# A change to a kernel

A Trainium2 kernel in Tile for eight cores. Each change is traced through the code before it is run; then its result is given, and at the end why.

## The inputs

From the reference program:

~~~python
D_MODEL = 1024
BATCH = 1
SEQ = 1024
DEPTH = 1
GDN_HEADS = 4
GDN_DK = 128
GDN_DV = 128
GDN_CONV = 4
GDN_CHUNK = 64
HG_HEADS = 4
HG_DF = 128
HG_DI = 128
HG_CHUNK = 16
N_BRANCH = 2
NORM_EPS = 1e-6
GDN_QK = GDN_HEADS * GDN_DK
GDN_V = GDN_HEADS * GDN_DV
HG_F = HG_HEADS * HG_DF
HG_I = HG_HEADS * HG_DI
SPLIT_SIZES = [2 * GDN_QK + GDN_V,
               GDN_HEADS,
               GDN_HEADS,
               GDN_V,
               HG_F,
               HG_F,
               HG_I,
               HG_I,
               N_BRANCH * D_MODEL]
IN_COLS = sum(SPLIT_SIZES)
SPLIT_IDX = [int(v) for v in np.cumsum(SPLIT_SIZES)[:-1]]
kernel_name = "hybrid_gdn_hgrn2_gated_merge"
_drawn_inputs = setup_float32
def setup_float32(seed: int = 0) -> dict:
    key = jax.random.key(0)
    ks = jax.random.split(key, 12)
    f32 = jnp.float32
    x = jax.random.normal(ks[0], (BATCH, SEQ, D_MODEL), f32)
    norm_w = 1.0 + 0.02 * jax.random.normal(ks[1], (DEPTH, D_MODEL), f32)
    w_in = jax.random.normal(ks[2], (DEPTH, D_MODEL, IN_COLS), f32) * D_MODEL ** -0.5
    conv_w = jax.random.normal(ks[3], (DEPTH, GDN_CONV, 2 * GDN_QK + GDN_V), f32) * GDN_CONV ** -0.5
    a_log = jnp.log(jax.random.uniform(ks[4], (DEPTH, GDN_HEADS), f32, 1.0, 16.0))
    dt = jnp.exp(jax.random.uniform(ks[5], (DEPTH, GDN_HEADS), f32, np.log(1e-3), np.log(1e-1)))
    dt_bias = dt + jnp.log(-jnp.expm1(-dt))
    gdn_norm_w = 1.0 + 0.02 * jax.random.normal(ks[6], (DEPTH, GDN_DV), f32)
    hg_lb_logits = 0.1 * jax.random.normal(ks[7], (DEPTH, HG_F), f32)
    hg_norm_w = 1.0 + 0.02 * jax.random.normal(ks[8], (DEPTH, HG_DI), f32)
    w_branch = jax.random.normal(ks[9], (DEPTH, N_BRANCH, GDN_V, D_MODEL), f32) * GDN_V ** -0.5
    w_out = jax.random.normal(ks[10], (DEPTH, D_MODEL, D_MODEL), f32) * D_MODEL ** -0.5
    final_norm_w = 1.0 + 0.02 * jax.random.normal(ks[11], (D_MODEL,), f32)
    return {"x": x, "norm_w": norm_w, "w_in": w_in, "conv_w": conv_w, "a_log": a_log,
            "dt_bias": dt_bias, "gdn_norm_w": gdn_norm_w, "hg_lb_logits": hg_lb_logits,
            "hg_norm_w": hg_norm_w, "w_branch": w_branch, "w_out": w_out,
            "final_norm_w": final_norm_w}
def setup_float32(seed=0):
    import zlib
    import numpy as np
    out = dict(_drawn_inputs(seed))
    spreads = {}
    factors = {'norm_w': 3.095, 'gdn_norm_w': 8.0, 'hg_norm_w': 8.0, 'final_norm_w': 2.827}
    for name, (base, spread) in spreads.items():
        noise = np.random.default_rng([zlib.crc32(name.encode()), seed]).standard_normal(out[name].shape)
        drawn = base * np.exp(spread * noise) if base else spread * noise
        out[name] = __import__('jax').numpy.asarray(drawn.astype(out[name].dtype))
    for name, factor in factors.items():
        out[name] = (out[name] * factor).astype(out[name].dtype)
    return out
def setup_inputs():
    return {k: jnp.asarray(v).astype(jnp.bfloat16) for k, v in setup_float32(0).items()}
~~~

## The kernel

This version passes the check below. Parts that the changes do not touch are left out, as marked.

~~~python
import numpy as np
import ml_dtypes
import concourse.bass as bass
from concourse import mybir
from concourse.replica_groups import PhysicalAddress, crosses_d2d, dma_engine_bitmask_d2d, get_dma_mask_from_physical, logical_to_physical_core_id
AF = mybir.ActivationFunctionType
ALU = mybir.AluOpType
AX = mybir.AxisListType
BF = mybir.dt.bfloat16
F32 = mybir.dt.float32
U16 = mybir.dt.uint16
GROUP = [list(range(8))]
EPS = 1e-6
LEVELS = (1, 2, 4, 8, 16, 32, 64)
def input_shard_spec():
    return {
        "x": (None, "hbm", None),
        "a_log": (None, ("core_a", "core_b")),
        "dt_bias": (None, ("core_a", "core_b")),
    }
def _consts():
    r = np.arange(128)
    j, i = r[:, None], r[None, :]
    ident = (j == i).astype(np.float32)
    U = (j <= i).astype(np.float32)
    SU = (j > i).astype(np.float32)
    LM = []
# ... lines 28 to 42 left out
def kernel(tc, ins, outs):
# ... lines 44 to 52 left out
    with tc.sbuf_pool(name="sb", bufs=1) as sb, tc.psum_pool(name="ps", bufs=1) as pp:
        def after(inst, *deps):
            for d in deps:
                tc.add_manual_dep(inst.ins, d.ins.name, mybir.DependencyInfo(mybir.DependencyClass.NoSync, mybir.DependencyReason.DATA), reason="order")
            return inst
        def tap(name, tag, dt=F32):
            return pp.tile([128, 512 if dt == F32 else 1024], dt, name=name, tag=tag, bufs=2)
        idt = sb.tile([128, 256], BF, name="idt")
# ... lines 61 to 63 left out
        xta = sb.tile([128, 4, 1024], BF, name="xta", tag="xA")
        xt = [xta[:, t, :] for t in range(4)]
        xhl = sb.tile([32, 128], BF, name="xhl")
        nrows = sb.tile([8, 128], BF, name="nrows")
        rows = sb.tile([12, 128], BF, name="rows")
        pc = sb.tile([128, 16], F32, name="pct")
        W12 = sb.tile([128, 8, 392], BF, name="W12", tag="wB")
        W1, W2 = W12[:, :, 8:136], W12[:, :, 136:392]
        WAB = W12[:, :, 0:8]
# ... lines 73 to 82 left out
        alog = sb.tile([128, 1], BF, name="alog")
        dtb = sb.tile([128, 1], BF, name="dtb")
        nc.gpsimd.dma_start(out=alog[:], in_=ins["a_log"][:, :].to_broadcast([128, 1]))
        nc.gpsimd.dma_start(out=dtb[:], in_=ins["dt_bias"][:, :].to_broadcast([128, 1]))
        cf = sb.tile([128, cf_np.shape[1]], F32, name="cft")
        h_s = pid_s // 2
        WCa = sb.tile([128, 5, 8, 128], BF, name="WCa", tag="wA")
        WC = {nm: WCa[:, i, :, :] for i, nm in enumerate("kqvhf")}
        def wload(dst, off):
            nc.sync.dma_start(out=dst, in_=wv[:, :, bass.ds(h_s * 128 + off, 128)])
# ... lines 93 to 98 left out
        evh = sb.tile([32, 8, 128], BF, name="evh", tag="ev1")
# ... lines 100 to 104 left out
        rows2 = sb.tile([2, 128], BF, name="rows2")
# ... lines 106 to 109 left out
        HS = cf[0:32, 512:516]
# ... lines 111 to 113 left out
        cb = sb.tile([128, cb_np.shape[1] - 256], BF, name="cbt")
        nc.sync.dma_start(out=cb[:], in_=cb_d[:, 256:])
        LM = [cb[:, l * 128:128 + l * 128] for l in range(8)]
# ... lines 117 to 120 left out
        WG = sb.tile([128, 8, 2048], BF, name="WG")
        for k in range(8):
            nc.sync.dma_start(out=WG[:, k, :], in_=wv[:, k, 4104:6152])
        WB = sb.tile([128, 8, 1024], BF, name="WB")
# ... lines 125 to 127 left out
        xo = sb.tile([128, 1024], BF, name="xo")
        nc.sync.dma_start(out=xo[:], in_=x[bass.ds(h_s * 128, 128), :])
        fnw = sb.tile([128, 1024], BF, name="fnw")
        nc.sync.dma_start(out=fnw[:], in_=ins["final_norm_w"][:].rearrange("(o d) -> o d", o=1).to_broadcast([128, 1024]))
        WOh = []
        for k in range(2):
            WOh.append(sb.tile([128, 4, 1024], BF, name=f"WO{k}", tag="w" + "AB"[k]))
            nc.sync.dma_start(out=WOh[k][:],
                              in_=ins["w_out"][0].rearrange("(k p) e -> p k e", p=128)[:, k * 4:k * 4 + 4, :])
        mhalf = sb.tile([128, 16], F32, name="mhalf")
        nc.gpsimd.memset(mhalf[:, 0:8], -0.5)
        nc.gpsimd.memset(mhalf[:, 8:16], 0.5)
        zb = sb.tile([128, 128], BF, name="zb")
        nc.vector.memset(zb[:], 0.0)
        wz = sb.tile([128, 512], BF, name="wz")
        nc.vector.memset(wz[:], 0.0)
        send = sb.tile([128, 2, 4, 2, 128], BF, name="send")
        nc.vector.memset(send[:], 0.0)
        ssx = sb.tile([128, 8], F32, name="ssx")
        nc.vector.memset(ssx[:], 1.0)
        epst = sb.tile([128, 1], F32, name="epst")
        nc.vector.memset(epst[:], EPS)
        oneb = sb.tile([128, 1], BF, name="oneb")
        nc.vector.memset(oneb[:], 1.0)
        junk = sb.tile([128, 512], BF, name="junk")
        pid_i = nc.vector.memset(junk[:, bass.ds(pid_v // 2, 1)], 0.0)
        def rsqrt(dst, src, n, scale, eps):
            tmp = sb.tile([128, 16], F32, name=f"rs{n}_{dst.tensor.name}")
            nc.gpsimd.tensor_scalar(out=tmp[:, 0:n], in0=src, scalar1=scale, scalar2=eps, op0=ALU.mult, op1=ALU.add)
            nc.gpsimd.tensor_tensor(out=dst, in0=tmp[:, 0:n], in1=mhalf[:, 0:n], op=ALU.pow)
        xnT = sb.tile([128, 8, 516], BF, name="xnT")
        scr = sb.tile([128, 2, 1024], BF, name="scr", tag="xB")
        nw = sb.tile([128, 8], F32, name="nw")
        lnx = sb.tile([128, 8], F32, name="lnx")
        rsx = sb.tile([128, 8], F32, name="rsx")
# ... lines 163 to 167 left out
        for t in range(4):
# ... lines 169 to 172 left out
            if t == 3:
                rpw = tap("rpw", "g", BF)
                nc.tensor.transpose(rpw[:, 0:12], rows[:], ident[0:12, 0:12])
                rw = sb.tile([128, 12], F32, name="rw")
# ... lines 177 to 196 left out
        dg = sb.tile([128, 12, 128], BF, name="dg")
# ... lines 198 to 205 left out
        ssh = sb.tile([32, 1], F32, name="ssh")
        sh_i = nc.vector.scalar_tensor_tensor(out=scr[0:32, 1, 0:128], in0=xh, scalar=1.0, in1=xh, op0=ALU.mult, op1=ALU.mult, accum_out=ssh[:])
        rrow = sb.tile([128, 516], F32, name="rrow")
# ... lines 209 to 214 left out
        hi = sb.tile([128, 4, 128], BF, name="hi")
        hqT = sb.tile([128, 512], BF, name="hqT")
        zz = sb.tile([128, 4, 256], BF, name="zz")
        SEG = {"q": 0, "k": 1, "v": 2}
        def proj_c(nm):
            pm = tap(f"pm{nm}", "h")
            ph = tap(f"ph{nm}", "f")
            for k in range(8):
                pc_m[nm, k] = nc.tensor.matmul(pm[:], lhsT=WC[nm][:, k, :], rhs=xnT[:, k, 4:516], start=(k == 0), stop=(k == 7))
            for k in range(8):
                nc.tensor.matmul(ph[:, 0:4], lhsT=WC[nm][:, k, :], rhs=xnT[:, k, 0:4], start=(k == 0), stop=(k == 7))
            pcs = sb.tile([128, 516], BF, name=f"pc{nm}", tag="pcs", bufs=3)
            after(nc.vector.tensor_tensor(out=pcs[:, 0:4], in0=ph[:, 0:4], in1=rrow[:, 0:4], op=ALU.mult), vz_i)
            pi_ = nc.vector.tensor_tensor(out=pcs[:, 4:516], in0=pm[:], in1=rrow[:, 4:516], op=ALU.mult)
            after(pi_, vz_i)
            pcs_[nm] = pcs
        cv_m, pc_m = {}, {}
        def conv(nm):
            cv = tap(f"cv{nm}", "f")
            for tp_ in range(4):
                m_ = nc.tensor.matmul(cv[:], lhsT=dg[:, tp_ * 3 + SEG[nm], :], rhs=pcs_[nm][:, 1 + tp_:513 + tp_], start=(tp_ == 0), stop=(tp_ == 3))
                if tp_ == 0:
                    cv_first[nm] = m_
                cv_m[nm, tp_] = m_
            chT[nm] = sb.tile([128, 512], BF, name=f"{nm}T")
            return after(nc.scalar.activation(out=chT[nm][:], in_=cv[:], func=AF.Silu), pre18)
        pm = tap("pmk", "h")
        for lo in (0, 128, 256, 384):
            for k in range(8):
                m_ = nc.tensor.matmul(pm[:, lo:lo + 128], lhsT=WC["k"][:, k, :], rhs=xnT[:, k, 4 + lo:132 + lo], start=(k == 0), stop=(k == 7))
                if lo == 384 and k == 0:
                    after(m_, pka_i, hp_i)
                if lo == 384 and k == 4:
                    for t in range(4):
                        prr_i = after(nc.tensor.transpose(prr[:, t * 128:(t + 1) * 128], rsx[:, t:t + 1].to_broadcast([128, 128]), IDf), m_)
                    prh = tap("prh", "g")
                    prh_i = after(nc.tensor.matmul(prh[:, 0:4], lhsT=ssh[:].to_broadcast([32, 128]), rhs=HS, start=True, stop=True), prr_i)
                if lo == 384 and k == 5:
                    after(m_, prh_i)
            pka_i = m_
        rr_i = nc.vector.tensor_copy(rrow[:, 4:516], prr[:])
        after(nc.scalar.activation(out=lnx[:, 4:8], in_=prh[:, 0:4], func=AF.Ln, scale=1.0 / 1024, bias=epst[:]), rsx_i)
# ... lines 257 to 261 left out
        pcs = sb.tile([128, 516], BF, name="pck", tag="pcs", bufs=3)
        pcs_["k"] = pcs
        pck_i = nc.vector.tensor_tensor(out=pcs[:, 4:516], in0=pm[:], in1=rrow[:, 4:516], op=ALU.mult)
        after(nc.vector.tensor_tensor(out=pcs[:, 0:4], in0=ph[:, 0:4], in1=rrow[:, 0:4], op=ALU.mult), pck_i)
        ab2 = sb.tile([128, 4, 2], F32, name="ab2")
# ... lines 267 to 269 left out
        ua = sb.tile([128, 4], F32, name="ua")
        nc.vector.tensor_scalar(out=ua[:], in0=ab2[:, :, 0], scalar1=dtb[:], scalar2=None, op0=ALU.add)
        na = sb.tile([128, 4], F32, name="na")
        nc.vector.scalar_tensor_tensor(out=na[:], in0=ua[:], scalar=-1.0, in1=ua[:], op0=ALU.mult, op1=ALU.min)
        ea = sb.tile([128, 1], F32, name="ea")
        ea_i = after(nc.scalar.activation(out=ea[:], in_=alog[:], func=AF.Exp), rsx_i)
        e4 = sb.tile([128, 4], F32, name="e4")
        nc.scalar.activation(out=e4[:], in_=na[:], func=AF.Exp)
        l4 = sb.tile([128, 4], F32, name="l4")
        l4_i = nc.scalar.activation(out=l4[:], in_=e4[:], func=AF.Ln, bias=1.0)
        bb = sb.tile([128, 4], F32, name="bb")
        nc.vector.tensor_scalar(out=bb[:], in0=ab2[:, :, 1], scalar1=-1.0, scalar2=80.0, op0=ALU.mult, op1=ALU.min)
        be = sb.tile([128, 4], F32, name="be")
        be_i = nc.scalar.activation(out=be[:], in_=bb[:], func=AF.Exp)
        pre0 = after(nc.scalar.preload_act_table_set("exp_and_others"), l4_i, be_i, ea_i, rsh_i)
        nbe = sb.tile([128, 4], F32, name="nbe")
        nc.vector.tensor_scalar(out=nbe[:], in0=be[:], scalar1=-1.0, scalar2=-1.0, op0=ALU.mult, op1=ALU.add)
        sp = sb.tile([128, 4], F32, name="sp")
        nc.vector.scalar_tensor_tensor(out=sp[:], in0=ua[:], scalar=0.0, in1=l4[:], op0=ALU.max, op1=ALU.add)
        g = sb.tile([128, 4], F32, name="g")
# ... lines 290 to 292 left out
        gs = sb.tile([128, 4, 128], F32, name="gs", tag="f5", bufs=4)
# ... lines 294 to 301 left out
        thk = sb.tile([128, 512], BF, name="thk", tag="f5", bufs=4)
        thk_i = after(nc.scalar.activation(out=thk[:], in_=cvk[:], func=AF.Tanh, scale=0.5), pre0)
        kT = sb.tile([128, 512], BF, name="kT")
        kT_i = nc.vector.scalar_tensor_tensor(out=kT[:], in0=thk[:], scalar=1.0, in1=cvk[:], op0=ALU.add, op1=ALU.mult)
        E = sb.tile([128, 4, 128], BF, name="E")
# ... lines 307 to 311 left out
        sq = sb.tile([128, 2, 512], BF, name="sq", tag="f5", bufs=4)
        sq_i = nc.vector.tensor_tensor(out=sq[:, 0, :], in0=kT[:], in1=kT[:], op=ALU.mult)
        pss = tap("pss", "g")
        for t in range(4):
            pss_last = nc.tensor.matmul(pss[:, t:t + 1], lhsT=sq[:, 0, t * 128:(t + 1) * 128], rhs=oneb[:], start=True, stop=True)
        pss_i = pss_last
        pg = tap("pg", "i")
        pg0_i = after(nc.tensor.matmul(pg[:, 0:4], lhsT=Uf, rhs=g[:], start=True, stop=True), pss_last)
        pg1_i = nc.tensor.matmul(pg[:, 4:8], lhsT=SUf, rhs=g[:], start=True, stop=True)
        pg_i = nc.tensor.matmul(pg[:, 8:12], lhsT=ONEf, rhs=g[:], start=True, stop=True)
        eg = sb.tile([128, 12], F32, name="eg")
        eg_i = after(nc.scalar.activation(out=eg[:], in_=pg[:, 0:12], func=AF.Exp), pre0)
        pre18 = after(nc.scalar.preload_act_table_set("silu_and_others"), E_i, thk_i, eg_i)
        ss = sb.tile([128, 8], F32, name="ss")
        ccd = sb.tile([128, 4], F32, name="ccd")
        nc.vector.scalar_tensor_tensor(out=ccd[:], in0=pss[:, 0:4], scalar=4.0 * EPS, in1=nbe[:], op0=ALU.add, op1=ALU.mult)
        ncc = sb.tile([128, 4], F32, name="ncc")
        ncc_i = nc.vector.reciprocal(ncc[:], ccd[:])
        cc = sb.tile([128, 4], F32, name="cc")
        N = sb.tile([128, 4, 128], BF, name="N")
        VZ = sb.tile([128, 4, 2, 128], BF, name="VZ")
        V0 = sb.tile([128, 4, 128], BF, name="V0")
        m4 = lambda m: m.unsqueeze(1).to_broadcast([128, 4, 128])
        m2 = lambda m: m.unsqueeze(1).to_broadcast([128, 2, 128])
        NL = [None] + [sb.tile([128, 4, 128], BF, name=f"NL{l}") for l in range(1, 7)]
        X1 = sb.tile([128, 4, 128], BF, name="X1")
        p24 = []
        for hh in range(2):
            p2 = tap(f"p2_{hh}", "i")
            p24.append(p2[:].rearrange("p (t g c) -> p t g c", t=2, g=2))
        for hh in range(2):
            hs = slice(2 * hh, 2 * hh + 2)
            for t in (2 * hh, 2 * hh + 1):
                n_i = nc.vector.scalar_tensor_tensor(out=N[:, t, :], in0=pKK[:, t * 128:(t + 1) * 128], scalar=ncc[:, t:t + 1], in1=E[:, t, :], op0=ALU.mult, op1=ALU.mult)
            nc.vector.tensor_tensor(out=V0[:, hs, :], in0=N[:, hs, :], in1=m2(LM[0]), op=ALU.mult)
            vz_i = nc.vector.tensor_tensor(out=V0[:, hs, :], in0=V0[:, hs, :], in1=m2(ident), op=ALU.add)
            if hh == 0:
                vz0_i = vz_i
            else:
                n3_i = n_i
            first = None
            for t2 in range(2):
                m_ = nc.tensor.matmul(p24[hh][:, t2, 1, :], lhsT=V0[:, 2 * hh + t2, :], rhs=ident, start=(first is None), stop=False, skip_group_check=True)
                if first is None:
                    first = m_
                else:
                    after(m_, first)
            z0_i = nc.scalar.activation(out=VZ[:, hs, 1, :], in_=p24[hh][:, :, 1, :], func=AF.Copy)
            if hh == 0:
                p20_i = m_
            else:
                p21_i = m_
            nc.vector.tensor_tensor(out=NL[1][:, hs, :], in0=N[:, hs, :], in1=m2(LM[1]), op=ALU.mult)
        after(nc.vector.tensor_scalar(out=ss[:, 0:4], in0=pss[:, 0:4], scalar1=4.0 * EPS, scalar2=None, op0=ALU.add), vz_i)
        after(nc.vector.tensor_scalar(out=cc[:], in0=ncc[:], scalar1=-1.0, scalar2=None, op0=ALU.mult), vz_i)
        vs = [None] * 7
        p1m = {}
        for l in range(1, 7):
            if l == 1:
                nc.vector.tensor_tensor(out=NL[2][:], in0=N[:], in1=m4(LM[2]), op=ALU.mult)
                nc.vector.tensor_tensor(out=NL[3][:], in0=N[:], in1=m4(LM[3]), op=ALU.mult)
            elif l < 5:
                after(nc.vector.tensor_tensor(out=NL[l + 2][:], in0=N[:], in1=m4(LM[l + 2]), op=ALU.mult), vs[l - 1])
            Vl = lambda t: V0[:, t, :] if l == 1 else VZ[:, t, 0, :]
            for hh in range(2):
                hs = slice(2 * hh, 2 * hh + 2)
                p1 = tap(f"p1_{l}{hh}", "g")
                for t2 in range(2):
                    t = 2 * hh + t2
                    p1m[l, hh, t2] = after(nc.tensor.matmul(p1[:, t2 * 128:(t2 + 1) * 128], lhsT=NL[l][:, t, :], rhs=VZ[:, t, 1, :], start=True, stop=True), p21_i)
                nc.scalar.activation(out=X1[:, hs, :], in_=p1[:, 0:256].rearrange("p (t c) -> p t c", t=2), func=AF.Copy)
                for t2 in range(2):
                    t = 2 * hh + t2
                    if l < 6:
                        nc.tensor.matmul(p24[hh][:, t2, 1, :], lhsT=Vl(t), rhs=X1[:, t, :], start=False, stop=False, skip_group_check=True)
                for t2 in range(2):
                    t = 2 * hh + t2
                    lastmm = nc.tensor.matmul(p24[hh][:, t2, 0, :], lhsT=X1[:, t, :], rhs=Vl(t), start=False, stop=(l == 6 and t2 == 1), skip_group_check=True)
                if l < 6:
                    nc.scalar.activation(out=VZ[:, hs, 1, :], in_=p24[hh][:, :, 1, :], func=AF.Copy)
                vs[l] = nc.vector.tensor_tensor(out=VZ[:, hs, 0, :], in0=p24[hh][:, :, 0, :], in1=V0[:, hs, :], op=ALU.add)
        V = VZ[:, :, 0, :]
        vlast = lastmm
        phf = tap("phf", "h")
        for k in range(8):
            m_ = nc.tensor.matmul(phf[:], lhsT=WC["f"][:, k, :], rhs=xnT[:, k, 4:516], start=(k == 0), stop=(k == 7))
            after(m_, pka_i if k < 4 else pE_i if k == 4 else pg0_i)
            if k == 5:
                after(pg1_i, m_)
            elif k == 6:
                after(m_, pg1_i)
                after(pg_i, m_)
            elif k == 7:
                after(m_, pg_i)
        fx = sb.tile([128, 512], F32, name="fx", tag="f5", bufs=4)
        fx_i = after(nc.vector.tensor_tensor(out=fx[:], in0=phf[:], in1=rrow[:, 4:516], op=ALU.mult), vz0_i)
        after(n3_i, fx_i)
        th = sb.tile([128, 512], F32, name="th", tag="f5", bufs=4)
        after(nc.scalar.activation(out=th[:], in_=fx[:], func=AF.Tanh, scale=0.5), pre18, z0_i)
        PP = sb.tile([128, 512], F32, name="PP")
        after(nc.vector.tensor_scalar(out=PP[:], in0=th[:], scalar1=0.5, scalar2=0.5, op0=ALU.mult, op1=ALU.add), vz_i)
        khT = sb.tile([128, 512], BF, name="khT")
        after(nc.scalar.activation(out=khT[:], in_=th[:], func=AF.Copy, scale=-0.5, bias=0.5), z0_i)
        pq = tap("phq", "h")
        for k in range(8):
            after(nc.tensor.matmul(pq[:], lhsT=WC["h"][:, k, :], rhs=xnT[:, k, 4:516], start=(k == 0), stop=(k == 7)), pss_i)
        after(nc.vector.tensor_tensor(out=hqT[:], in0=pq[:], in1=rrow[:, 4:516], op=ALU.mult), vz_i)
        pn = tap("pn", "h")
        for t in range(4):
            for k in range(8):
                after(nc.tensor.matmul(pn[:, t * 128:(t + 1) * 128], lhsT=xnT[:, k, 4 + t * 128:132 + t * 128], rhs=W1[:, k, :], start=(k == 0), stop=(k == 7)), p21_i)
            nc.scalar.activation(out=hi[:, t, :], in_=pn[:, t * 128:(t + 1) * 128], func=AF.Copy, scale=rsx[:, t:t + 1])
        rpn = tap("rpn", "f", BF)
        nc.tensor.transpose(rpn[:, 0:2], rows2[:], ident[0:2, 0:2])
        rw2 = sb.tile([128, 2], F32, name="rw2")
        nc.vector.tensor_copy(rw2[:], rpn[:, 0:2])
        skd = sb.tile([128, 4], F32, name="skd")
        nc.vector.tensor_tensor(out=skd[:], in0=cc[:], in1=eg[:, 4:8], op=ALU.mult)
        pkn = tap("pkn", "f", BF)
        for t in range(4):
            nc.tensor.transpose(pkn[:, t * 128:(t + 1) * 128], kT[:, t * 128:(t + 1) * 128], ident)
        neg_ = sb.tile([128, 4], F32, name="neg_")
        nc.gpsimd.tensor_scalar(out=neg_[:], in0=eg[:, 0:4], scalar1=-1.0, scalar2=None, op0=ALU.mult)
        dgl = sb.tile([128, 4, 128], BF, name="dgl")
        for t in range(4):
            nc.gpsimd.tensor_scalar(out=dgl[:, t, :], in0=ident, scalar1=eg[:, 8 + t:9 + t], scalar2=None, op0=ALU.mult)
        R = sb.tile([128, 4, 256], BF, name="R")
        kd = sb.tile([128, 4, 128], BF, name="kd")
        for t in range(4):
            nc.scalar.activation(out=R[:, t, 128:256], in_=pkn[:, t * 128:(t + 1) * 128], func=AF.Copy, scale=neg_[:, t:t + 1])
            nc.scalar.activation(out=kd[:, t, :], in_=pkn[:, t * 128:(t + 1) * 128], func=AF.Copy, scale=skd[:, t:t + 1])
        proj_c("v")
        after(p1m[2, 0, 0], pc_m["v", 1])
        conv("v")
        vT = chT["v"]
        svr = sb.tile([128, 4], F32, name="svr")
        svr_i = nc.gpsimd.tensor_tensor(out=svr[:], in0=ss[:, 0:4], in1=mhalf[:, 8:12], op=ALU.pow)
        pvn = tap("pvn", "f", BF)
        for t in range(4):
            nc.tensor.transpose(pvn[:, t * 128:(t + 1) * 128], vT[:, t * 128:(t + 1) * 128], ident)
        for t in range(4):
            nc.scalar.activation(out=R[:, t, 0:128], in_=pvn[:, t * 128:(t + 1) * 128], func=AF.Copy, scale=svr[:, t:t + 1])
        zz_i, zm = [], {}
        def zproj(t, tag, pz=None):
            lo = 0 if pz is None else 256
            if pz is None:
                pz = tap(f"pz{t}", tag)
            for k in range(8):
                m_ = nc.tensor.matmul(pz[:, lo:lo + 256], lhsT=xnT[:, k, 4 + t * 128:132 + t * 128], rhs=W2[:, k, :], start=(k == 0), stop=(k == 7))
                if k in (0, 4):
                    zm[t, k] = m_
            if t != 2:
                for t_ in ((2, 3) if t == 3 else (t,)):
                    o = 256 if t_ == 3 else 0
                    zz_i.append(nc.scalar.activation(out=zz[:, t_, :], in_=pz[:, o:o + 256], func=AF.Copy, scale=rsx[:, t_:t_ + 1]))
            return pz
        zproj(0, "f")
        proj_c("q")
        qT_i = conv("q")
        qT = chT["q"]
        nc.scalar.activation(out=sq[:, 1, :], in_=qT[:], func=AF.Square)
        psq = tap("psq", "f")
        for t in range(4):
            nc.tensor.matmul(psq[:, t:t + 1], lhsT=sq[:, 1, t * 128:(t + 1) * 128], rhs=oneb[:], start=True, stop=True)
        nc.vector.tensor_scalar(out=ss[:, 4:8], in0=psq[:, 0:4], scalar1=EPS, scalar2=None, op0=ALU.add)
        pKQ = tap("pKQ", "f")
        for t in range(4):
            s_ = slice(t * 128, (t + 1) * 128)
            kq_i = nc.tensor.matmul(pKQ[:, s_], lhsT=kT[:, s_], rhs=qT[:, s_], start=True, stop=True)
            if t == 0:
                kq0_i = kq_i
        Eu = sb.tile([128, 4, 128], BF, name="Eu")
        Eu_i = nc.gpsimd.tensor_tensor(out=Eu[:], in0=E[:], in1=m4(UPb), op=ALU.mult)
        aq = sb.tile([128, 4, 128], BF, name="aq")
        for t in range(4):
            s_ = slice(t * 128, (t + 1) * 128)
            nc.vector.scalar_tensor_tensor(out=aq[:, t, :], in0=pKQ[:, s_], scalar=cc[:, t:t + 1], in1=Eu[:, t, :], op0=ALU.mult, op1=ALU.mult)
        egb = sb.tile([128, 4], BF, name="egb")
        nc.gpsimd.tensor_copy(egb[:], eg[:, 0:4])
        pGr = tap("pGr", "f", BF)
        for t in range(4):
            nc.tensor.transpose(pGr[:, t * 128:(t + 1) * 128], egb[:, t:t + 1].to_broadcast([128, 128]), ident)
        qeG = sb.tile([128, 512], BF, name="qeG")
        nc.vector.tensor_tensor(out=qeG[:], in0=pGr[:, 0:512], in1=qT[:], op=ALU.mult)
        UW = sb.tile([128, 4, 256], BF, name="UW")
        for hf_ in range(2):
            pu = tap(f"pu{hf_}", "g")
            for t2 in range(2):
                t = hf_ * 2 + t2
                nc.tensor.matmul(pu[:, t2 * 256:(t2 + 1) * 256], lhsT=V[:, t, :], rhs=R[:, t, :], start=True, stop=True)
            dst = UW[:, hf_ * 2:hf_ * 2 + 2, :]
            src = pu[:].rearrange("p (t c) -> p t c", t=2)
            nc.scalar.activation(out=dst, in_=src, func=AF.Copy)
        pT = tap("pT", "i")
        for t in range(4):
            pT_i = nc.tensor.matmul(pT[:, t * 128:(t + 1) * 128], lhsT=UW[:, t, 128:256], rhs=kd[:, t, :], start=True, stop=True)
            if t == 0:
                after(pT_i, cv_first["q"])
            elif t == 1:
                after(cv_m["q", 1], pT_i)
            elif t == 2:
                after(pT_i, cv_m["q", 1])
        zproj(1, "i")
        TT = sb.tile([128, 4, 128], BF, name="TT")
        TT_i = nc.vector.tensor_tensor(out=TT[:].rearrange("p t c -> p (t c)"), in0=pT[:], in1=dgl[:].rearrange("p t c -> p (t c)"), op=ALU.add)
        after(cv_m["q", 2], pT_i)
# ... lines 518 to 520 left out
        W2T = sb.tile([128, 4, 128], BF, name="W2T")
        nc.vector.tensor_tensor(out=W2T[:].rearrange("p t c -> p (t c)"), in0=pW2[:], in1=qeG[:], op=ALU.add)
        SP = [None] * 5
        xch = sb.tile([128, 128], BF, name="xch")
        xchH = sb.tile([128, 128], BF, name="xchH")
        SP[0] = sb.tile([128, 256], BF, name="SP0")
        nc.gpsimd.memset(SP[0][:, 0:128], 0.0)
        nc.gpsimd.tensor_copy(SP[0][:, 128:256], ident)
        for t in range(4):
            pS = tap(f"pS{t}", "g")
            smm = nc.tensor.matmul(pS[:, 0:256], lhsT=TT[:, t, :], rhs=SP[t][:], start=True, stop=False, skip_group_check=True)
            s3_i = nc.tensor.matmul(pS[:, 0:128], lhsT=kd[:, t, :], rhs=UW[:, t, 0:128], start=False, stop=True, skip_group_check=True)
            if t == 0:
                s0_i = s3_i
            if t < 3:
                SP[t + 1] = sb.tile([128, 256], BF, name=f"SP{t + 1}")
                nc.scalar.activation(out=SP[t + 1][:], in_=pS[:, 0:256], func=AF.Copy)
            else:
                nc.scalar.activation(out=xch[:, 0:128], in_=pS[:, 0:128], func=AF.Copy)
        after(zm[1, 0], s0_i)
        after(zm[1, 4], s3_i)
        pWP = tap("pWP", "i")
        WP = sb.tile([128, 4, 128], BF, name="WP")
# ... lines 544 to 547 left out
        for t in range(4):
            s_ = slice(t * 128, (t + 1) * 128)
            m_ = nc.tensor.matmul(oG[:, s_], lhsT=aq[:, t, :], rhs=UW[:, t, 0:128], start=(t == 0), stop=False, skip_group_check=True)
            if t == 0:
                first = m_
            else:
                after(m_, first)
            if t:
                nc.tensor.matmul(oG[:, s_], lhsT=W2T[:, t, :], rhs=SP[t][:, 0:128], start=False, stop=False, skip_group_check=True)
        SS = sb.tile([128, 512], F32, name="SS")
        nc.gpsimd.memset(SS[:], 1.0)
        f0 = sb.tile([128, 512], F32, name="f0", tag="f5", bufs=4)
        f0_i = nc.gpsimd.tensor_scalar(out=f0[:], in0=th[:], scalar1=0.5, scalar2=0.5, op0=ALU.mult, op1=ALU.add)
        TL = [f0[:]]
        after(f0_i, svr_i)
        for l in range(1, 8):
            n = 512 >> l
            tl = sb.tile([128, n], F32, name=f"TL{l}")
# ... lines 566 to 569 left out
        for l, h in enumerate(LEVELS):
            sel = lambda ap, par: ap.rearrange("p (b two h) -> p b two h", two=2, h=h)[:, :, par, :]
            tot = lambda par: TL[l].rearrange("p (b two) -> p b two", two=2)[:, :, par:par + 1].to_broadcast([128, 256 // h, h])
            qk = sb.tile([128, 512], BF, name=f"qk{l}")
            if l == 0:
                nc.gpsimd.tensor_copy(sel(qk[:], 0), sel(khT[:], 0))
            else:
                k_i = nc.gpsimd.tensor_tensor(out=sel(qk[:], 0), in0=sel(khT[:], 0), in1=sel(SS[:], 0), op=ALU.mult)
                if l == 4:
                    qk4_i = k_i
            nc.vector.tensor_tensor(out=sel(qk[:], 1), in0=sel(hqT[:], 1), in1=sel(PP[:], 1), op=ALU.mult)
            nc.gpsimd.tensor_tensor(out=sel(SS[:], 0), in0=sel(SS[:], 0), in1=tot(1), op=ALU.mult)
            nc.vector.tensor_tensor(out=sel(PP[:], 1), in0=sel(PP[:], 1), in1=tot(0), op=ALU.mult)
            qks.append(qk)
        qg = sb.tile([128, 4, 128], BF, name="qg")
        qg_i = nc.gpsimd.tensor_tensor(out=qg[:].rearrange("p t c -> p (t c)"), in0=hqT[:], in1=PP[:], op=ALU.mult)
        kdT = sb.tile([128, 512], BF, name="kdT")
        kd_i = nc.gpsimd.tensor_tensor(out=kdT[:], in0=khT[:], in1=SS[:], op=ALU.mult)
        after(Eu_i, kd_i)
        kd_i = Eu_i
        after(qg_i, kd_i)
        kd_i = qg_i
        xg = sb.tile([128, 8, 128], BF, name="xg")
        after(nc.gpsimd.tensor_tensor(out=xg[:], in0=xnT[:, :, bass.ds((pid_g // 2) * 128 + 4, 128)],
                                      in1=rrow[:, bass.ds((pid_g // 2) * 128 + 4, 128)].unsqueeze(1).to_broadcast([128, 8, 128]), op=ALU.mult), kd_i)
        pkd = tap("pkd", "h", BF)
        for t in range(4):
            nc.tensor.transpose(pkd[:, t * 128:(t + 1) * 128], kdT[:, t * 128:(t + 1) * 128], ident)
        hkd = sb.tile([128, 512], BF, name="hkd")
        nc.scalar.activation(out=hkd[:], in_=pkd[:, 0:512], func=AF.Copy)
        glh = TL[7]
        pSh = tap("pSh", "f")
        for t in range(4):
            nc.tensor.matmul(pSh[:, t * 128:(t + 1) * 128], lhsT=hkd[:, t * 128:(t + 1) * 128], rhs=hi[:, t, :], start=True, stop=True)
        SH = [None] * 5
        shbs = []
        for t in range(4):
            s_ = slice(t * 128, (t + 1) * 128)
            if t == 0:
                SH[1] = sb.tile([128, 128], F32, name="SH1")
                nc.vector.tensor_copy(SH[1][:], pSh[:, s_])
            else:
                SH[t + 1] = sb.tile([128, 128], F32, name=f"SH{t + 1}")
                dst = SH[t + 1][:] if t < 3 else xchH[:]
                xh_i = nc.vector.scalar_tensor_tensor(out=dst, in0=SH[t][:], scalar=glh[:, t:t + 1], in1=pSh[:, s_], op0=ALU.mult, op1=ALU.add)
            if t < 3:
                shb = sb.tile([128, 128], BF, name=f"shb{t + 1}")
                nc.gpsimd.tensor_copy(shb[:], SH[t + 1][:])
                shbs.append(shb)
        SMa = sb.tile([128, 4, 128], BF, name="SMa")
        nc.gpsimd.memset(SMa[:], 0.0)
        for l in (0, 1, 2, 3, 6, 7):
            psc = tap(f"psc{l}", "h")
            for t in range(4):
                s_ = slice(t * 128, (t + 1) * 128)
                m_ = nc.tensor.matmul(psc[:, s_], lhsT=(khT[:, s_] if l == 7 else qks[l][:, s_]), rhs=(hqT[:, s_] if l == 7 else qks[l][:, s_]),
                                      start=True, stop=True)
            if l == 0:
                after(cv_first["q"], m_)
            elif l == 1:
                after(kq0_i, m_)
            if l == 6:
                for ll, h in ((5, 32), (4, 16)):
                    for t in range(4):
                        for b in range(0, 128, 2 * h):
                            o = t * 128 + b
                            nc.tensor.matmul(psc[b:b + h, o + h:o + 2 * h], lhsT=qks[ll][:, o:o + h], rhs=qks[ll][:, o + h:o + 2 * h], start=True, stop=True)
            msk = LM[7] if l == 6 else (ident if l == 7 else LM[l])
            sma_i = nc.vector.copy_predicated(out=SMa[:], mask=m4(msk.bitcast(U16)), data=v4(psc[:]))
            if l == 6:
                sma6_i = sma_i
        oH = tap("oH", "h")
        first = None
        for t in range(4):
            omm = nc.tensor.matmul(oH[:, t * 128:(t + 1) * 128], lhsT=SMa[:, t, :], rhs=hi[:, t, :], start=(first is None), stop=False, skip_group_check=True)
            if first is None:
                first = oh_first = omm
            else:
                after(omm, first)
        for t in range(3):
            omm = nc.tensor.matmul(oH[:, (t + 1) * 128:(t + 2) * 128], lhsT=qg[:, t + 1, :], rhs=shbs[t][:], start=False, stop=False, skip_group_check=True)
            after(omm, first)
        zproj(3, "f", zproj(2, "f"))
        erq = sb.tile([128, 4], F32, name="erq")
        nc.gpsimd.tensor_scalar(out=erq[:], in0=ss[:, 4:8], scalar1=128.0 * EPS, scalar2=None, op0=ALU.mult)
        DD = sb.tile([128, 4], F32, name="DD")
        after(nc.vector.tensor_copy(DD[:, 1:2], glh[:, 0:1]), xh_i)
        after(nc.vector.tensor_tensor(out=DD[:, 2:3], in0=glh[:, 0:1], in1=glh[:, 1:2], op=ALU.mult), xh_i)
        nc.vector.tensor_tensor(out=DD[:, 3:4], in0=DD[:, 2:3], in1=glh[:, 2:3], op=ALU.mult)
        SIN = sb.tile([128, 256], BF, name="SIN")
        evS = [sb.tile([128, 8, 128], BF, name=f"evS{i_}", tag=f"ev{i_}") for i_ in range(2)]
        with tc.collective(replica_groups=GROUP, shared_outs=[evS[0][:], evS[1][:]], sems=2) as ccx:
            for i_, src in ((0, xch), (1, xchH)):
                inc = ccx.remote_dma_broadcast_einops(evS[i_][:], src[:], remote_sem=ccx.sems[i_], repeat="R p f -> S p R f")
            sins = []
            for i_ in (0, 1):
                ccx.wait_inc(ccx.sems[i_], inc, acquire=[evS[i_][:]])
                sins.append(nc.vector.tensor_scalar(out=SIN[:, i_ * 128:(i_ + 1) * 128].unsqueeze(1), in0=evS[i_][:, bass.ds((pid_v // 2) * 2, 1), :], scalar1=smask, scalar2=None, op0=ALU.mult))
        for t in range(4):
            gmm = after(nc.tensor.matmul(oG[:, t * 128:(t + 1) * 128], lhsT=(W2T if t == 0 else WP)[:, t, :], rhs=SIN[:, 0:128], start=False, stop=(t == 3), skip_group_check=True))
        after(sma6_i, sins[0])
        after(oh_first, gmm)
        SD = sb.tile([128, 4, 128], BF, name="SD")
        for t in range(4):
            if t:
                sd_i = nc.vector.tensor_scalar(out=SD[:, t, :], in0=SIN[:, 128:256], scalar1=DD[:, t:t + 1], scalar2=None, op0=ALU.mult)
            hmm = nc.tensor.matmul(oH[:, t * 128:(t + 1) * 128], lhsT=qg[:, t, :], rhs=(SD[:, t, :] if t else SIN[:, 128:256]), start=False, stop=(t == 3), skip_group_check=True)
            after(hmm, gmm)
            if t == 0:
                hmm0 = hmm
        TG = sb.tile([128, 16, 128], BF, name="TG")
        tgs = []
        gm = {}
        def gate(c, dep):
            pgt = tap(f"pgt{c}", "g" if c < 2 else "f")
            for d in range(4):
                for k in range(8):
                    m_ = nc.tensor.matmul(pgt[:, d * 128:(d + 1) * 128], lhsT=WG[:, k, (c * 4 + d) * 128:(c * 4 + d + 1) * 128], rhs=xg[:, k, :], start=(k == 0), stop=(k == 7))
                    if k == 0 and d == 0 and dep is not None:
                        after(m_, dep)
                    gm[c, d, k] = m_
            tgs.append(after(nc.scalar.activation(out=TG[:, c * 4:c * 4 + 4, :], in_=v4(pgt[:]), func=AF.Tanh, scale=0.5), pre18))
            return m_
        def gaff(c, dep):
            return after(nc.vector.tensor_scalar(out=TG[:, c * 4:c * 4 + 4, :], in0=TG[:, c * 4:c * 4 + 4, :], scalar1=0.5, scalar2=0.5, op0=ALU.mult, op1=ALU.add), dep)
        sso = sb.tile([128, 8], F32, name="sso")
        yn = sb.tile([128, 2, 4, 128], BF, name="yn")
        yo = sb.tile([128, 2, 4, 128], BF, name="yo")
        fbs = []
        gl_ = hmm
        for b, o_ in ((0, oG), (1, oH)):
            c_ = slice(b * 4, b * 4 + 4)
            for t in range(4):
                s_ = slice(t * 128, (t + 1) * 128)
                acc = sso[:, b * 4 + t:b * 4 + t + 1]
                sq_o = nc.scalar.activation(out=junk[:, 128:256], in_=o_[:, s_], func=AF.Square, accum_out=acc)
            if b == 0:
                sqg_i = sq_o
            else:
                sqh_ = sq_o
        sz = sb.tile([128, 4, 256], BF, name="sz")
        for b in range(2):
            sz_i = after(nc.scalar.activation(out=sz[:, :, b * 128:b * 128 + 128], in_=zz[:, :, b * 128:b * 128 + 128], func=AF.Silu), pre18, sqg_i)
        for b in range(2):
            c_ = slice(b * 4, b * 4 + 4)
            tf = sb.tile([128, 4], F32, name=f"tf{b}")
            if b == 0:
                tf0_i = nc.vector.scalar_tensor_tensor(out=tf[:], in0=sso[:, c_], scalar=1.0 / 128, in1=erq[:], op0=ALU.mult, op1=ALU.add)
            else:
                nc.vector.tensor_scalar(out=tf[:], in0=sso[:, c_], scalar1=1.0 / 128, scalar2=EPS, op0=ALU.mult, op1=ALU.add)
            fb = sb.tile([128, 4], F32, name=f"fb{b}")
            nc.gpsimd.tensor_tensor(out=fb[:], in0=tf[:], in1=mhalf[:, 0:4], op=ALU.pow)
            fbs.append(fb)
        after(sins[1], tf0_i)
        gate(0, gmm)
        after(oh_first, gm[0, 0, 2])
        after(gm[0, 0, 3], omm)
        after(hmm0, gm[0, 2, 7])
        after(gm[0, 3, 0], hmm)
        gate(1, gm[0, 3, 7])
        rcv = [sb.tile([128, 8, 128], BF, name=f"rcv{b}", tag=f"ev{b}") for b in range(2)]
        with tc.collective(replica_groups=GROUP, shared_outs=[rcv[0][:], rcv[1][:]], sems=2) as ccy:
            for b, o_ in ((0, oG), (1, oH)):
                fb = fbs[b]
                for t in range(4):
                    if b == 0:
                        yn_i = nc.vector.scalar_tensor_tensor(out=yn[:, b, t, :], in0=o_[:, t * 128:(t + 1) * 128], scalar=fb[:, t:t + 1],
                                                              in1=sz[:, t, b * 128:(b + 1) * 128], op0=ALU.mult, op1=ALU.mult)
                        after(yn_i, sd_i)
                    else:
                        after(nc.scalar.activation(out=yn[:, b, t, :], in_=o_[:, t * 128:(t + 1) * 128], func=AF.Copy, scale=fb[:, t:t + 1]), sz_i)
                if b == 1:
                    for u in range(2):
                        nc.vector.tensor_tensor(out=yn[:, b, 2 * u:2 * u + 2, :], in0=yn[:, b, 2 * u:2 * u + 2, :], in1=sz[:, 2 * u:2 * u + 2, 128:256], op=ALU.mult)
                py = tap(f"py{b}", "i", BF)
                for t in range(4):
                    py_i = after(nc.tensor.transpose(py[:, t * 128:(t + 1) * 128], yn[:, b, t, :], ident), gm[1, 0, 7] if b == 0 else gm[2, 3, 7])
                if b == 0:
                    after(gm[1, 1, 0], py_i)
                    gate(2, gm[1, 3, 7])
                else:
                    gl_ = gate(3, py_i)
                snd_i = nc.vector.tensor_scalar(out=send[:, b, :, bass.ds(pid_v % 2, 1), :], in0=v4(py[:, 0:512]).unsqueeze(2), scalar1=rw2[:, b:b + 1],
                                                scalar2=None, op0=ALU.mult)
                inc = ccy.remote_dma_broadcast_einops(rcv[b][:], send[:, b].rearrange("p h s c -> p (h s) c"), remote_sem=ccy.sems[b], rearrange="R P S F -> S P R F")
            for c in range(2):
                gaf_i = gaff(c, snd_i)
            for b in range(2):
                ccy.wait_inc(ccy.sems[b], inc, acquire=[rcv[b][:]])
                yo_i = after(nc.vector.tensor_copy(yo[:, b], rcv[b][:].rearrange("p (h s) f -> p h s f", s=2)[:, :, bass.ds(pid_v % 2, 1), :].rearrange("p h o f -> p h (o f)")), gaf_i)
                if b == 0:
                    gaf_i = gaff(2, yo_i)
            gaff(3, yo_i)
        mT = sb.tile([128, 8, 128], BF, name="mT")
        for c in range(2):
            mm_ = []
            for b in (0, 1):
                pb = tap(f"pb{c}{b}", "gi"[b])
                for d in range(4):
                    for h in range(4):
                        pb_i = nc.tensor.matmul(pb[:, d * 128:(d + 1) * 128], lhsT=WB[:, b * 4 + h, (c * 4 + d) * 128:(c * 4 + d + 1) * 128], rhs=yo[:, b, h, :], start=(h == 0), stop=(h == 3))
                        after(pb_i, pbl if (c, b) == (1, 0) else gl_)
                pbl = pb_i
                mb = sb.tile([128, 4, 128], BF, name=f"mb{c}{b}", tag=("mb", "sr")[c], bufs=2)
                mb_i = after(nc.vector.tensor_tensor(out=mb[:], in0=TG[:, b * 8 + c * 4:b * 8 + c * 4 + 4, :], in1=v4(pb[:]), op=ALU.mult), yo_i)
                mm_.append(mb)
                if c == 1 and b == 0:
                    after(mb_i, mt_i)
            mt_i = nc.vector.tensor_tensor(out=mT[:, c * 4:c * 4 + 4, :], in0=mm_[0][:], in1=mm_[1][:], op=ALU.add)
        ssf = sb.tile([128, 4], F32, name="ssf")
        parts = ((0, 512, "h"), (512, 256, "h"), (768, 256, "f"))
        hw = sb.tile([128, 1024], F32, name="hw")
        for e, (lo, n, tag) in enumerate(parts):
            po = tap(f"po{e}", tag)
            nc.tensor.matmul(po[:, 0:n], lhsT=ident, rhs=xo[:, lo:lo + n], start=True, stop=False)
            for k in range(8):
                m_ = nc.tensor.matmul(po[:, 0:n], lhsT=mT[:, k, :], rhs=WOh[k // 4][:, k % 4, lo:lo + n], start=False, stop=(k == 7))
                if k == 4 and e:
                    after(m_, po_i)
            po_i = m_
# ... lines 790 to 793 left out
        tfr = sb.tile([128, 1], F32, name="tfr")
        tfr_i = nc.vector.tensor_tensor(out=tfr[:], in0=ssf[:, 3:4], in1=ssf[:, 2:3], op=ALU.add)
        after(hw_i, tfr_i)
        rf = sb.tile([128, 1], F32, name="rf")
        nc.gpsimd.tensor_tensor(out=rf[:], in0=tfr[:], in1=mhalf[:, 0:1], op=ALU.pow)
        ev = [sb.tile([128, 8, 512], BF, name=f"evo{e}", tag="x" + "AB"[e]) for e in range(2)]
        hos = []
        for e in range(2):
            ho = sb.tile([128, 512], BF, name=f"ho{e}")
# ... lines 803 to 805 left out
        def store(ranks, e, lo=0, n=512):
            ranks = sorted(ranks)
            blk = lambda r: (r % 2) * 4 + r // 2
            while ranks:
                r1 = ranks.pop(0)
                r2 = next((r for r in ranks if blk(r) > blk(r1)), None)
                if r2 is None:
                    bs, rs = slice(blk(r1), blk(r1) + 1), slice(r1, r1 + 1)
                else:
                    ranks.remove(r2)
                    bs, rs = slice(blk(r1), blk(r2) + 1, blk(r2) - blk(r1)), slice(r1, r2 + 1, r2 - r1)
                nc.sync.dma_start(out=out_b[:, bs, e * 512 + lo:e * 512 + lo + n], in_=ev[e][:, rs, lo:lo + n])
# ... lines 818 to 847 left out
~~~

## The check

Each version is built for the chip and then run in the instruction-level simulator with its race detector on. The run must end, and the outputs must be finite and agree with the reference within bounds. A version can fail by a data race, a semaphore race, a deadlock, NaN or inf, wrong values, a read of memory that it has not written, or a refusal by the build. The simulator fills memory that was never written with NaN and refuses most reads of bytes that still belong to an earlier tile. Tile gives a tile its slot at its first write; tiles of one tag take their slots in the order in which the code first writes them, while other ready work may be reordered; a deadlock over slots is found when the kernel is built. The race detector takes semaphore waits and drains, with what follows from them, as order. Queue order serves between TensorE's matmuls and transposes, except in the row-tile case below; on another engine it does not order a compute instruction's write after an earlier compute instruction's read, whatever the distance. It also counts as data races, when nothing orders them, two engines on one PSUM bank and 32-partition quadrant, reads included; two matmuls from different row tiles of one tiling mode into one bank and quadrant; and two Pool instructions in which different Q7 cores both read or both write the same 16 partitions, the cores being counted from each operand's start partition. A wait on an engine's compute instruction covers its earlier compute instructions. Most reads of SBUF or PSUM bytes last written under another tensor's name are refused, padding included.

## Change 1, to the kernel above

~~~diff
--- before.py
+++ after.py
@@ -365,7 +365,7 @@
         after(nc.vector.tensor_scalar(out=ss[:, 0:4], in0=pss[:, 0:4], scalar1=4.0 * EPS, scalar2=None, op0=ALU.add), vz_i)
         after(nc.vector.tensor_scalar(out=cc[:], in0=ncc[:], scalar1=-1.0, scalar2=None, op0=ALU.mult), vz_i)
         vs = [None] * 7
-        p1m = {}
+        p1m, p2m = {}, {}
         for l in range(1, 7):
             if l == 1:
                 nc.vector.tensor_tensor(out=NL[2][:], in0=N[:], in1=m4(LM[2]), op=ALU.mult)
@@ -383,7 +383,8 @@
                 for t2 in range(2):
                     t = 2 * hh + t2
                     if l < 6:
-                        nc.tensor.matmul(p24[hh][:, t2, 1, :], lhsT=Vl(t), rhs=X1[:, t, :], start=False, stop=False, skip_group_check=True)
+                        m_ = nc.tensor.matmul(p24[hh][:, t2, 1, :], lhsT=Vl(t), rhs=X1[:, t, :], start=False, stop=False, skip_group_check=True)
+                        p2m.setdefault((l, hh), m_)
                 for t2 in range(2):
                     t = 2 * hh + t2
                     lastmm = nc.tensor.matmul(p24[hh][:, t2, 0, :], lhsT=X1[:, t, :], rhs=Vl(t), start=False, stop=(l == 6 and t2 == 1), skip_group_check=True)
@@ -441,7 +442,8 @@
             nc.scalar.activation(out=R[:, t, 128:256], in_=pkn[:, t * 128:(t + 1) * 128], func=AF.Copy, scale=neg_[:, t:t + 1])
             nc.scalar.activation(out=kd[:, t, :], in_=pkn[:, t * 128:(t + 1) * 128], func=AF.Copy, scale=skd[:, t:t + 1])
         proj_c("v")
-        after(p1m[2, 0, 0], pc_m["v", 1])
+        after(p1m[2, 0, 0], pc_m["v", 2])
+        after(p2m[1, 1], pc_m["v", 2])
         conv("v")
         vT = chT["v"]
         svr = sb.tile([128, 4], F32, name="svr")
@@ -458,8 +460,7 @@
                 pz = tap(f"pz{t}", tag)
             for k in range(8):
                 m_ = nc.tensor.matmul(pz[:, lo:lo + 256], lhsT=xnT[:, k, 4 + t * 128:132 + t * 128], rhs=W2[:, k, :], start=(k == 0), stop=(k == 7))
-                if k in (0, 4):
-                    zm[t, k] = m_
+                zm[t, k] = m_
             if t != 2:
                 for t_ in ((2, 3) if t == 3 else (t,)):
                     o = 256 if t_ == 3 else 0
@@ -624,6 +625,8 @@
                 s_ = slice(t * 128, (t + 1) * 128)
                 m_ = nc.tensor.matmul(psc[:, s_], lhsT=(khT[:, s_] if l == 7 else qks[l][:, s_]), rhs=(hqT[:, s_] if l == 7 else qks[l][:, s_]),
                                       start=True, stop=True)
+                if l == 0 and t == 0:
+                    pass
             if l == 0:
                 after(cv_first["q"], m_)
             elif l == 1:
@@ -677,6 +680,8 @@
             after(hmm, gmm)
             if t == 0:
                 hmm0 = hmm
+            elif t == 1:
+                hmm1 = hmm
         TG = sb.tile([128, 16, 128], BF, name="TG")
         tgs = []
         gm = {}
@@ -722,8 +727,9 @@
             fbs.append(fb)
         after(sins[1], tf0_i)
         gate(0, gmm)
-        after(oh_first, gm[0, 0, 2])
-        after(gm[0, 0, 3], omm)
+        after(oh_first, gm[0, 0, 7])
+        after(gm[0, 1, 0], omm)
+        after(hmm1, gm[0, 3, 3])
         after(hmm0, gm[0, 2, 7])
         after(gm[0, 3, 0], hmm)
         gate(1, gm[0, 3, 7])
~~~

### Trace

1. The diff, in order.
 - A dict `p2m` is made beside `p1m`.
 - In the level loop (l = 1..6), the matmul into `p24[hh][:, t2, 1, :]` (tag "i") is bound to `m_`, and the first per (l, hh) is kept in `p2m`.
 - After `proj_c("v")`, the edge on `p1m[2, 0, 0]` moves from `pc_m["v", 1]` to `pc_m["v", 2]`. A new edge puts `p2m[1, 1]` after `pc_m["v", 2]`.
 - `zm` now stores every k of `zproj`.
 - A `pass` is added in the `psc` loop.
 - `hmm1` names the t = 1 matmul of the `oH` state loop.
 - Gate 0 edges: `oh_first` after `gm[0, 0, 7]` (was 2), `gm[0, 1, 0]` after `omm` (was `gm[0, 0, 3]`), and new `hmm1` after `gm[0, 3, 3]`.

 No tile, shape, operand, tag or semaphore changes. All new edges are NoSync between TensorE instructions.

2. Does rebinding `m_` damage a later use? `p20_i` and `p21_i` are taken from `m_` before the level loop. The next user is the `phf` loop, which assigns `m_` before `after(m_, ...)`. The name is safe.

3. Do the keys exist? `p2m.setdefault((l, hh), m_)` runs for l = 1..5, hh = 0, 1, so (1, 1) holds the t2 = 0 matmul of level 1, second half. `pc_m["v", 2]` is filled by `proj_c("v")` just above. `pc_m` and `cv_m` are assigned after `def proj_c` but before the call. `gm` has keys (0, 0..3, 0..7) after `gate(0, gmm)`, and the new edges come after that call. `hmm1` is set on trip t = 1. No name is missing.

4. Can `p2m[1, 1]` waiting on `pc_m["v", 2]` close a loop? `pc_m["v", 2]` follows k = 0 and 1 into the same `pmv` region. `pmv` has tag "h", two slots. The visible first-write order there is `pmk`, `phf`, `phq`, `pn`, `pmv`. Its slot is that of `phq`, so it needs the `hqT` multiply to finish reading `pq`, and that multiply waits on `vz_i`. `vz_i` is the identity add into `V0` for hh = 1, before any level. `pn` must be first written earlier; its matmuls wait on `p21_i`, the V0 transposing matmul of hh = 1, also before level 1. `pn` takes the slot of `phf`, freed by `fx_i`, which waits on `vz0_i`. None of these needs X1, NL or a level-1 product.

5. Trace the other side. `p2m[1, 1]` reads `Vl(2)` = V0 and X1 of hh = 1, and writes the `p24[1]` bank, which is already allocated. Its delay holds back the VZ copy for hh = 1 and everything of level 2 hh = 1. The `WC["v"]` load and `xnT` do not use those. `phv` (tag "f") and the `pcs` multiply come after the k = 2 point and are not on the path. `p1_20` in tag "g" needs only the X1 copy of `p1_10` to free its slot. No cycle; the loop simply pauses until three projection matmuls have issued.

6. Does the pause spoil accumulation in `p24`? The only `start=True` there is the first V0 matmul, already ordered before the other by `after(m_, first)`. The inserted matmuls write a "h" bank. The Trainium skill says `first_mm` clears bits of one bank over the quadrants written, so `pmv`'s start cannot touch a "i" bank. Sums are unchanged.

7. `zm` with all k: the only printed readers are `zm[1, 0]` and `zm[1, 4]`, whose values are as before. The `pass` does nothing.

8. Gate 0, first pair. `oh_first` waits on `gm[0, 0, 7]`; the eight matmuls of d = 0 read WG and `xg` and wait on `gmm`. `gmm` needs SIN from `sins[0]`, not `oH`. `pgt0` is in tag "g", after `pS3`; its slot comes from `pS2`, read by the SP[3] copy. So d = 0 can finish without `oH`. Then `gm[0, 1, 0]` waits on `omm`, the t = 2 shbs matmul. `omm` needs `first`, which waits on `gm[0, 0, 7]`, and `qg` and `shbs[2]`, neither from the gates. It moves a whole d block rather than splitting d = 0 at k = 3. No cycle.

9. Gate 0, second group. `hmm0` waits on `gm[0, 2, 7]`. `after(gm[0, 3, 0], hmm)` uses the last `hmm`, t = 3. New: `hmm1` waits on `gm[0, 3, 3]`. The accumulation chain gives `gm[0, 3, 0]` before `gm[0, 3, 3]`. Hence hmm3, gm(3,0), gm(3,3), hmm1. Is there a path from hmm1 to hmm3? That would be a deadlock at build.

10. The operands of hmm3 are `qg[:, 3, :]` and `SD[:, 3, :]`, and it writes `oH` columns 384 to 511. hmm1 writes 128 to 255 and reads `SD[:, 1, :]`. Bytes are disjoint, so no RAW, WAR or WAW joins them. SD[3] is written by VectorE from SIN and DD, with no need of hmm1. What remains is the bank: both are TensorE writes to one bank, for which queue order suffices. If the scheduler also pinned trace order within a bank, the cycle would be real. The kernel's own `if first is None ... else: after(omm, first)` on disjoint columns of this same tile would be pointless under such a pin; it reads as code for a scheduler free to swap them. That supports no edge, without proving it.

11. If hmm3 goes first, are values right? `oH` was started by `oh_first`, and every other `omm` is after it. hmm3 accumulates with `start=False` onto its own columns, where bits are set. Its `stop=True` precedes hmm1; the Trainium skill states `last_mm` has no observable effect, and `skip_group_check=True` is on all of them. hmm1 still adds. The row tile is the full 128 rows for both, so no row-tile conflict arises.

12. Readers of `oH`: the Square activations and yn scaling read slices t after hmm t, and bank sharing across engines is serialised by Tile. hmm1 is later now, so `sso` for b = 1 is later, then `fb`, `yn`, `py1`. `py1` waits on `gm[2, 3, 7]`, gate 3 waits on `py_i`; gates 1 and 2 hang on `gm[0, 3, 7]`, `gm[1, 3, 7]`, and `pgt0`'s Tanh needs no `oH`. `sins[1]` waits on `tf0_i`, which needs only `oG` squares and `erq`. No loop.

13. Weighing: the edges only reorder TensorE work, data dependencies stand, and no new access is made. The one real risk is the hmm1 to hmm3 order of steps 9 and 10, a deadlock at build if same-bank matmuls are pinned in trace order. The riskiest edge is `after(hmm1, gm[0, 3, 3])`, closed by the disjoint `oH` columns `t * 128:(t + 1) * 128`. The forecast is a pass, with deadlock as the alternative.

Verdict before the run: it passes the check (chance of passing: 66 in 100).

### Result

The version deadlocked.

~~~text
concourse.bass_interp.DeadlockException: Deadlock detected!
Tile po1_1359 (needed by I-1360, InstMatmult from kernel.py::790) is waiting for a slot of tag 'h' of pool 'ps' (bufs=2); all of that tag's slots are held by oH_1015, po0_1347.
If the tiles on a line above must be live at the same time, raise bufs= for their tag or give some of them another tag.
Core 0, ins I-1066, InstMatmult from kernel.py::679 deadlocked waiting for instruction I-1122, InstMatmult from kernel.py::692 to start in instruction I-1066
Core 0, ins I-1068, InstMatmult from kernel.py::679 deadlocked waiting for instruction I-1066, InstMatmult from kernel.py::679 to start in instruction I-1068
Core 0, ins I-1070, InstMatmult from kernel.py::679 deadlocked waiting for instruction I-1068, InstMatmult from kernel.py::679 to start in instruction I-1070
Core 0, ins I-1079, InstActivation from kernel.py::710 deadlocked waiting for instruction I-1068, InstMatmult from kernel.py::679 to complete in instruction I-1079
Core 0, ins I-1079, InstActivation from kernel.py::710 deadlocked waiting for instruction I-1070, InstMatmult from kernel.py::679 to complete in instruction I-1079
Core 0, ins I-1080, InstActivation from kernel.py::710 deadlocked waiting for instruction I-1079, InstActivation from kernel.py::710 to complete in instruction I-1080
Core 0, ins I-1080, InstActivation from kernel.py::710 deadlocked waiting for instruction I-106
~~~

## Trying a fix

Step 9 found the cycle; step 10 wrongly dismissed its last link. I-1066 (`hmm1`) awaits I-1122 (`gm[0, 3, 3]`), behind `gm[0, 3, 0]`, which awaits I-1070 (`hmm`); I-1070 awaits I-1068, and I-1068 awaits I-1066. The gate's wait on `hmm` must follow `gm[0, 3, 3]`.

~~~diff
--- before.py
+++ after.py
@@ -732,5 +732,5 @@
         after(hmm1, gm[0, 3, 3])
         after(hmm0, gm[0, 2, 7])
-        after(gm[0, 3, 0], hmm)
+        after(gm[0, 3, 4], hmm)
         gate(1, gm[0, 3, 7])
         rcv = [sb.tile([128, 8, 128], BF, name=f"rcv{b}", tag=f"ev{b}") for b in range(2)]
~~~

`hmm1` still waits for `gm[0, 3, 3]`; the remaining state matmuls follow it, and only then does `gm[0, 3, 4]` run, so every edge points forward. The accumulations of `pgt0` and `oH` lie in different banks, so interleaving them harms no sum, and no tile or slot is added. The remaining risk is a second cycle hidden in the cut part of the message, possibly from the moved `oh_first` edges; this weighs little. Chance of passing: 90 in 100.

The patched version passed the check.

The run confirms that moving the gate's wait cures the cycle for the check, and that no second fault showed; the patched version was not run on a chip. The whole change stays. Given up is the kernel's own hold on k = 0 to 3 of d = 3, which no longer wait for hmm3. The cause's "must follow" is too strong: moving the `hmm1` edge to a gate matmul before `gm[0, 3, 0]` would also break the cycle.

## Why change 1 failed

The rule that decides the case comes from the message: TensorE writes to the one `oH` bank keep the order of the code in the queue, each waiting for the one before it to start, though their columns are disjoint and no printed edge joins them. Before the change `after(gm[0, 3, 0], hmm)` was safe, because no printed edge made an `hmm` wait for a d = 3 gate matmul.

On a chip. The build stops while the instructions are being ordered, so no program exists and nothing reaches a chip.

The trace in hindsight. Step 10 answered the question that step 9 left open from "Bytes are disjoint", and took the kernel's `after(omm, first)` on disjoint columns as a sign of a scheduler free to swap them. An explicit edge may be redundant, so that sign proves nothing.

The code pointed the other way: `after(gm[0, 3, 0], hmm)` and the `omm` edges on gate 0 use the last matmul of a loop to mark the end of the whole group, which holds only if its matmuls stay in order. `oH` is one tile in one bank.

Step 11's case of hmm3 first cannot arise. Step 12's "`pgt0`'s Tanh needs no `oH`" and "No loop" are also wrong: the Tanh reads the d = 3 columns, and through `after(gm[0, 3, 0], hmm)` these wait for hmm3, as does `gm[0, 3, 7]`, on which gate 1 hangs. Step 13 named the right edge as the riskiest but called it "closed by the disjoint `oH` columns".

Step 8 takes `pS2`'s slot for `pgt0` without saying that the tag of `oG` is not printed; the patched version passed, so no fault lay there. The slot counts in steps 4 and 5 recount correctly.

To carry over. When an edge is added between two TensorE groups already linked by another edge, walk both as a cycle and count matmuls into one bank of one PSUM tile as kept in the queue in the order written, even on disjoint columns.
